# A change to a kernel

A Trainium2 kernel in Tile. Each change is traced through the code before it is run; then its result is given, and at the end why.

## The inputs

From the reference program:

~~~python
D_MODEL = 1024
BATCH = 1
SEQ = 512
DEPTH = 1
DEC_BATCH = 1
DEC_SEQ = 2048
PAST_LEN = 128
D_MIX = D_MODEL
D_A = D_MIX // 2
N_HEADS_A = 4
HEAD_A = D_A // N_HEADS_A
CHUNK_A = 128
D_B = D_MIX - D_A
N_HEADS_B = 4
HEAD_V_B = D_B // N_HEADS_B
D_K_B = D_B // 2
HEAD_K_B = D_K_B // N_HEADS_B
GATE_RANK = 16
GATE_NORMALIZER = 16.0
CHUNK_B = 64
EPS = 1e-6
SPLITS = [D_A, D_A, D_A, D_K_B, D_K_B, D_B, D_B, GATE_RANK, GATE_RANK]
D_IN = sum(SPLITS)
kernel_name = "hybrid_gmlp_gla_bidir_encoder"
_first_inputs = setup_inputs
_narrow_inputs = setup_inputs
_drawn_inputs = setup_inputs
def setup_inputs(seed: int = 0) -> dict:
    key = jax.random.key(seed)
    ks = jax.random.split(key, 16)
    f32 = jnp.float32
    nrm = lambda k, shape, scale: jax.random.normal(k, shape, f32) * scale
    return {
        "x_prompt": nrm(ks[0], (BATCH, SEQ, D_MODEL), 1.0),
        "x_sample": nrm(ks[1], (DEC_BATCH, DEC_SEQ, D_MODEL), 1.0),
        "norm_pre": 1.0 + nrm(ks[2], (DEPTH, D_MODEL), 0.02),
        "w_in": nrm(ks[3], (DEPTH, D_MODEL, D_IN), D_MODEL ** -0.5),
        "w_sp": nrm(ks[4], (DEPTH, N_HEADS_A, CHUNK_A, CHUNK_A), 0.5 * CHUNK_A ** -0.5),
        "b_sp": 1.0 + nrm(ks[5], (DEPTH, N_HEADS_A, CHUNK_A), 0.02),
        "g_v_a": 1.0 + nrm(ks[6], (DEPTH, D_A), 0.02),
        "w_gk_fwd": nrm(ks[7], (DEPTH, GATE_RANK, D_K_B), GATE_RANK ** -0.5),
        "b_gk_fwd": nrm(ks[8], (DEPTH, D_K_B), 0.01),
        "w_gk_bwd": nrm(ks[9], (DEPTH, GATE_RANK, D_K_B), GATE_RANK ** -0.5),
        "b_gk_bwd": nrm(ks[10], (DEPTH, D_K_B), 0.01),
        "g_norm_b": 1.0 + nrm(ks[11], (DEPTH, HEAD_V_B), 0.02),
        "w_out": nrm(ks[12], (DEPTH, D_MIX, D_MODEL), D_MIX ** -0.5),
        "norm_post": 1.0 + nrm(ks[13], (DEPTH, D_MODEL), 0.02),
    }
def setup_inputs(seed=0):
    import zlib
    import numpy as np
    out = dict(_first_inputs(seed))
    spreads = {}
    factors = {'b_sp': 33.92,
     'g_v_a': 63.549,
     'b_gk_fwd': 29.659,
     'b_gk_bwd': 27.66,
     'g_norm_b': 19.428,
     'norm_post': 11.011}
    for name, (base, spread) in spreads.items():
        noise = np.random.default_rng([zlib.crc32(name.encode()), seed]).standard_normal(out[name].shape)
        drawn = base * np.exp(spread * noise) if base else spread * noise
        out[name] = __import__('jax').numpy.asarray(drawn.astype(out[name].dtype))
    for name, factor in factors.items():
        out[name] = (out[name] * factor).astype(out[name].dtype)
    return out
def setup_inputs(seed=0):
    out = dict(_narrow_inputs(seed))
    wider = {'b_sp': 5.27, 'g_v_a': 5.45, 'g_norm_b': 5.3, 'norm_post': 3.1}
    for name, times in wider.items():
        mean = out[name].mean()
        out[name] = (mean + times * (out[name] - mean)).astype(out[name].dtype)
    return out
def setup_inputs(seed=0):
    import zlib
    import numpy as np
    out = dict(_drawn_inputs(seed))
    spreads = {}
    factors = {}
    for name, (base, spread) in spreads.items():
        noise = np.random.default_rng([zlib.crc32(name.encode()), seed]).standard_normal(out[name].shape)
        drawn = base * np.exp(spread * noise) if base else spread * noise
        out[name] = __import__('jax').numpy.asarray(drawn.astype(out[name].dtype))
    for name, factor in factors.items():
        out[name] = (out[name] * factor).astype(out[name].dtype)
    return out
~~~

## The kernel

This version passes the check below.

~~~python
from contextlib import ExitStack
import concourse.bass as bass
import concourse.tile as tile
from concourse import bass_isa, mybir
from concourse._compat import with_exitstack
from concourse.masks import make_identity
F32 = mybir.dt.float32
F32R = mybir.dt.float32r
F16 = mybir.dt.float16
I32 = mybir.dt.int32
AF = mybir.ActivationFunctionType
ALU = mybir.AluOpType
AX = mybir.AxisListType
P = 128
D = 1024
KC = 8
BT = 512
NB = 5
H = 4
DK = 64
EPS = 1e-6
GN = 16.0
COL_U, COL_V, COL_Z, COL_Q, COL_VB, COL_ZB, COL_LR = 0, 512, 1024, 1536, 2048, 2560, 3072
XS = 1024.0
WS = 16384.0
VS = 512.0
@with_exitstack
def tile_hybrid_gmlp_gla(ctx: ExitStack, tc: tile.TileContext, x_prompt, x_sample, norm_pre, w_in,
                         w_sp, b_sp, g_v_a, w_gk_fwd, b_gk_fwd, w_gk_bwd, b_gk_bwd, g_norm_b,
                         w_out, norm_post, y_prompt, y_sample):
    nc = tc.nc
    PSUM = bass.MemoryType.PSUM
    cp = ctx.enter_context(tc.tile_pool(name="const", bufs=1))
    wp = ctx.enter_context(tc.tile_pool(name="wpool", bufs=6))
    hp = ctx.enter_context(tc.tile_pool(name="hpool", bufs=2))
    bp = ctx.enter_context(tc.tile_pool(name="big", bufs=3))
    xp = ctx.enter_context(tc.tile_pool(name="xpool", bufs=2))
    tp = ctx.enter_context(tc.tile_pool(name="temps", bufs=1))
    sp = ctx.enter_context(tc.tile_pool(name="small", bufs=3))
    dp = ctx.enter_context(tc.tile_pool(name="scratch", bufs=1, space=bass.MemoryType.DRAM))
    pj = ctx.enter_context(tc.tile_pool(name="ps_proj", bufs=2, space=PSUM))
    pt = ctx.enter_context(tc.tile_pool(name="ps_tr", bufs=2, space=PSUM))
    psx = ctx.enter_context(tc.tile_pool(name="ps_sc", bufs=1, space=PSUM))
    po = ctx.enter_context(tc.tile_pool(name="ps_out", bufs=2, space=PSUM))
    def xrows(t, n):
        if t < 512:
            return x_prompt[0, t:t + n, :]
        return x_sample[0, t - 512:t - 512 + n, :]
    def yrows(t, n):
        if t < 512:
            return y_prompt[0, t:t + n, :]
        return y_sample[0, t - 512:t - 512 + n, :]
    scr = [dp.tile([P, 4, 5, BT], F32, name=f"scr{b}", tag=f"scr{b}") for b in range(NB)]
    ident = cp.tile([P, P], F32, name="ident")
    make_identity(nc, ident)
    neghalf = cp.tile([P, 4], F32, name="neghalf")
    nc.vector.memset(neghalf, -0.5)
    npre = cp.tile([P, KC], F32, name="npre")
    nc.sync.dma_start(out=npre, in_=norm_pre[0].rearrange("(k p) -> p k", p=P))
    anp = cp.tile([P, KC], F32, name="anp")
    nc.scalar.activation(anp, npre, AF.Abs)
    ones1 = cp.tile([1, P], F32, name="ones1")
    nc.vector.memset(ones1, 1.0)
    early, mains, aux, late = [], [], [], []
    def step(tasks, rev=False):
        for g in list(reversed(tasks) if rev else tasks):
            if next(g, "end") == "end":
                tasks.remove(g)
    def slot(main=None, new=(), first=(), rev=False, bg=0):
        early.extend(first)
        aux.extend(new)
        step(mains)
        step(early)
        step(aux, rev)
        work(bg)
        if main is not None:
            mains.append(main)
            next(main)
        for f in late:
            f()
        late.clear()
    hT = [None] * NB
    def x_square(xt, junk, name):
        ms = sp.tile([P, 1], F32, name=f"xms{name}", tag="xms", bufs=4)
        nc.scalar.activation(junk, xt, AF.Square, accum_out=ms)
        return ms
    def x_scale(ms):
        nc.vector.tensor_scalar(ms, ms, 1.0 / (D * XS * XS), EPS / (XS * XS), op0=ALU.mult, op1=ALU.add)
        nc.gpsimd.tensor_tensor(ms, ms, neghalf[:, 0:1], op=ALU.pow)
        return ms
    def x_split(b, i, xs, xt, ms):
        nc.scalar.activation(xs[:, 0, :], xt, AF.Copy, scale=ms)
        nc.vector.scalar_tensor_tensor(xs[:, 1, :], xt, ms, xs[:, 0, :], op0=ALU.mult, op1=ALU.subtract)
    def x_transpose(b, i, xs):
        for a in range(2):
            nc.sync.dma_start_transpose(out=hT[b][:, :, a, i * P:(i + 1) * P], in_=xs[:, a, :])
    def g_xprep(b, i, brief=False):
        xt = xp.tile([P, D], F32, name=f"x{b}_{i}", tag="x")
        nc.sync.dma_start(out=xt, in_=xrows(b * BT + i * P, P))
        yield
        xs = xp.tile([P, 2, D], F16, name=f"xs{b}_{i}", tag="x")
        ms = x_scale(x_square(xt, xs[:, 0, :], f"{b}_{i}"))
        if not brief:
            yield
        x_split(b, i, xs, xt, ms)
        yield
        if i == 0:
            hT[b] = hp.tile([P, KC, 2, BT], F16, name=f"hT{b}", tag="hT")
        x_transpose(b, i, xs)
    def x0_transpose(i, xt):
        trs = []
        for j in range(2):
            tr = pt.tile([P, 4, P], F32, name=f"xtr{i}_{j}", tag="tr")
            for k in range(4):
                nc.tensor.transpose(tr[:, k, :], xt[:, (4 * j + k) * P:(4 * j + k + 1) * P], ident)
            trs.append(tr)
        return trs
    def x0_hi(i, trs):
        for j in range(2):
            nc.scalar.activation(hT[0][:, 4 * j:4 * j + 4, 0, i * P:(i + 1) * P], trs[j], AF.Copy)
    def x0_lo(i, trs, j):
        nc.vector.tensor_tensor(hT[0][:, 4 * j:4 * j + 4, 1, i * P:(i + 1) * P], trs[j],
                                hT[0][:, 4 * j:4 * j + 4, 0, i * P:(i + 1) * P], op=ALU.subtract)
    def pow2_below(m2, name):
        nc.vector.tensor_scalar(m2, m2, 1e-30, None, op0=ALU.max)
        e = sp.tile([m2.shape[0], 1], F32, name=f"e_{name}", tag=f"s_e{m2.shape[0]}", bufs=2)
        nc.vector.tensor_scalar(e.bitcast(I32), m2.bitcast(I32), 0x7F800000, None, op0=ALU.bitwise_and)
        return e
    def row_bound(mx, name):
        nc.vector.tensor_tensor(mx, mx, anp, op=ALU.mult)
        m1 = sp.tile([P, 1], F32, name=f"m1_{name}", tag="s_m1", bufs=2)
        nc.vector.tensor_reduce(m1, mx, axis=AX.X, op=ALU.max)
        return m1
    def all_max(m1, name):
        m2 = sp.tile([P, 1], F32, name=f"m2_{name}", tag="s_m2", bufs=2)
        nc.gpsimd.partition_all_reduce(m2, m1, channels=P, reduce_op=bass_isa.ReduceOp.max)
        return m2
    def scales(e, name):
        inv = sp.tile([P, 1], F32, name=f"inv_{name}", tag="s_inv", bufs=2)
        nc.vector.reciprocal(inv, e)
        nps = sp.tile([P, KC], F32, name=f"nps_{name}", tag="s_nps", bufs=3)
        nc.vector.tensor_scalar(nps, npre, inv, WS, op0=ALU.mult, op1=ALU.mult)
        ev = cp.tile([P, 1], F32, name=f"ev_{name}")
        nc.vector.tensor_scalar(ev, e, 1.0 / (XS * WS), None, op0=ALU.mult)
        return nps, ev
    w_rows = w_in[0].rearrange("(k p) c -> p k c", p=P)
    def split_k(hi, lo, r, s):
        nc.scalar.activation(hi, r, AF.Copy, scale=s)
        nc.vector.scalar_tensor_tensor(lo, r, s, hi, op0=ALU.mult, op1=ALU.subtract)
    raws, rawt, W, EV, EVH = {}, {}, {}, {}, {}
    def wload(col, name, where, halves=(0, 1)):
        if 0 in halves:
            pool, tag = (wp, "W") if where == "W" else (hp, "hT")
            r = pool.tile([P, KC, 512], F32, name=f"raw_{name}", tag=tag)
            raws[name] = [r[:, k, :] for k in range(KC)]
            rawt[name] = r
        for j in halves:
            nc.sync.dma_start(out=rawt[name][:, 4 * j:4 * j + 4, :], in_=w_rows[:, 4 * j:4 * j + 4, col:col + 512])
    def g_wprep(name):
        mx = sp.tile([P, KC], F32, name=f"mx_{name}", tag="s_mx", bufs=2)
        pool, tag = (pt, "tr") if name == "zb" else (po, "ok")
        junk = pool.tile([P, 512], F32, name=f"absj_{name}", tag=tag)
        for k in range(0, KC, 2):
            nc.scalar.activation(junk, raws[name][k], AF.Abs, accum_out=mx[:, k:k + 1])
            if name == "zb" and k in (0, 4):
                nc.scalar.activation(junk, raws[name][k + 1], AF.Abs, accum_out=mx[:, k + 1:k + 2])
            else:
                nc.vector.tensor_reduce(mx[:, k + 1:k + 2], raws[name][k + 1], axis=AX.X, op=ALU.max,
                                        apply_absolute_value=True)
            yield
        m2 = all_max(row_bound(mx, name), name)
        yield
        nps, EV[name] = scales(pow2_below(m2, name), name)
        EVH[name] = cp.tile([P, 1], F32, name=f"evh_{name}")
        nc.gpsimd.tensor_scalar(EVH[name], EV[name], DK ** -0.5 if name == "qk" else 0.5, None, op0=ALU.mult)
        w = wp.tile([P, KC, 2, 512], F16, name=f"w_{name}", tag="W")
        W[name] = w
        pool_k = () if name == "zb" else (2, 5)
        for k in pool_k:
            nc.gpsimd.tensor_tensor(raws[name][k], raws[name][k], nps[:, k:k + 1].to_broadcast([P, 512]), op=ALU.mult)
        if pool_k:
            yield
        for n, k in enumerate([k for k in range(KC) if k not in pool_k]):
            split_k(w[:, k, 0, :], w[:, k, 1, :], raws[name][k], nps[:, k:k + 1])
            yield
            if pool_k and n % 3 == 2:
                k = pool_k[n // 3]
                nc.scalar.activation(w[:, k, 0, :], raws[name][k], AF.Copy)
                nc.gpsimd.tensor_tensor(w[:, k, 1, :], raws[name][k], w[:, k, 0, :], op=ALU.subtract)
                yield
    background = []
    def work(n):
        for _ in range(n):
            while background and next(background[0], "end") == "end":
                background.pop(0)
    def load_lr():
        raws["lr"] = tp.tile([P, KC, 32], F32, name="raw_lr", tag="ga")
        nc.sync.dma_start(out=raws["lr"], in_=w_rows[:, :, COL_LR:COL_LR + 32])
    def g_wprep_lr():
        r = raws["lr"]
        mx = sp.tile([P, KC], F32, name="mx_lr", tag="s_mx", bufs=2)
        nc.vector.tensor_reduce(mx, r, axis=AX.X, op=ALU.max, apply_absolute_value=True)
        m2 = all_max(row_bound(mx, "lr"), "lr")
        yield
        nps, EV["lr"] = scales(pow2_below(m2, "lr"), "lr")
        w = cp.tile([P, KC, 64], F16, name="w_lr")
        W["lr"] = w
        nc.vector.tensor_tensor(r, r, nps.rearrange("p (k o) -> p k o", o=1).to_broadcast([P, KC, 32]), op=ALU.mult)
        nc.scalar.activation(w[:, :, 0:32], r, AF.Copy)
        nc.vector.tensor_tensor(w[:, :, 32:64], r, w[:, :, 0:32], op=ALU.subtract)
    C = {}
    def load_consts():
        C["wsp_raw"] = tp.tile([P, H, P], F32, name="wsp_raw", tag="pr")
        nc.sync.dma_start(out=C["wsp_raw"], in_=w_sp[0].rearrange("h i j -> i h j"))
        C["gk_raw"] = tp.tile([16, 2, H, DK], F32, name="gk_raw", tag="kt")
        nc.sync.dma_start(out=C["gk_raw"][:, 0], in_=w_gk_fwd[0].rearrange("r (h d) -> r h d", d=DK))
        nc.sync.dma_start(out=C["gk_raw"][:, 1], in_=w_gk_bwd[0].rearrange("r (h d) -> r h d", d=DK))
        bgk = C["bgk"] = cp.tile([P, H], F32, name="bgk")
        nc.sync.dma_start(out=bgk[0:64], in_=b_gk_fwd[0].rearrange("(h p) -> p h", p=DK))
        nc.sync.dma_start(out=bgk[64:128], in_=b_gk_bwd[0].rearrange("(h p) -> p h", p=DK))
        bsp = C["bsp"] = cp.tile([P, H, P], F32, name="bsp")
        nc.sync.dma_start(out=bsp, in_=b_sp[0].partition_broadcast(P))
        gv = C["gv"] = cp.tile([P, H], F32, name="gv")
        nc.sync.dma_start(out=gv, in_=g_v_a[0].rearrange("(h p) -> p h", p=P))
        gnorm = C["gnorm"] = cp.tile([P, 1], F32, name="gnorm")
        nc.sync.dma_start(out=gnorm, in_=g_norm_b[0].rearrange("(p o) -> p o", o=1))
    def g_consts():
        jlec = cp.tile([P, P], F32, name="jlec")
        nc.gpsimd.memset(jlec, 1.0)
        nc.gpsimd.affine_select(out=jlec, in_=jlec, compare_op=ALU.is_ge, fill=0.0, base=0,
                                pattern=[[1, P]], channel_multiplier=-1)
        C["jmask"] = jlec.bitcast(I32).rearrange("p (o c) -> p o c", o=1).to_broadcast([P, H, P])
        C["smask"] = smask = cp.tile([P, 2 * BT], F16, name="smask")
        nc.gpsimd.memset(smask, 1.0)
        nc.gpsimd.memset(smask.rearrange("p (c t) -> p c t", t=P)[:, :, 0:1], 0.0)
        gk_hi = tp.tile([16, 2, H, DK], F32R, name="gk_hi", tag="ob")
        nc.scalar.activation(gk_hi, C["gk_raw"], AF.Copy)
        gk_lo = tp.tile([16, 2, H, DK], F32R, name="gk_lo", tag="S")
        nc.gpsimd.tensor_tensor(gk_lo, C["gk_raw"], gk_hi.bitcast(F32), op=ALU.subtract)
        wgs = tp.tile([P, H, 2, DK], F32, name="wgs", tag="t3")
        nc.gpsimd.memset(wgs, 0.0)
        yield
        for d in range(2):
            for j, part in enumerate((gk_hi, gk_lo, gk_hi)):
                r0 = 64 * d + 16 * j
                nc.sync.dma_start(out=wgs[r0:r0 + 16, :, d, :], in_=part[:, d].bitcast(F32))
        yield
        wg = C["wg"] = cp.tile([P, H, 2, DK], F32R, name="wg")
        nc.vector.tensor_copy(wg, wgs)
    def g_consts_sp():
        m_sp = sp.tile([P, 1], F32, name="m_sp", tag="s_m1", bufs=2)
        nc.vector.tensor_reduce(m_sp, C["wsp_raw"], axis=AX.XY, op=ALU.max, apply_absolute_value=True)
        m2 = all_max(m_sp, "sp")
        yield
        e_sp = pow2_below(m2, "sp")
        s_sp = sp.tile([P, 1], F32, name="s_sp", tag="s_inv", bufs=2)
        nc.vector.reciprocal(s_sp, e_sp)
        nc.vector.tensor_scalar(s_sp, s_sp, WS, None, op0=ALU.mult)
        nc.vector.tensor_scalar(C["gv"], C["gv"], e_sp, 1.0 / (WS * VS), op0=ALU.mult, op1=ALU.mult)
        wtr = pt.tile([P, H, P], F32, name="wtr", tag="tr")
        def mm():
            for h in range(H):
                nc.tensor.transpose(wtr[:, h, :], C["wsp_raw"][:, h, :], ident)
        late.append(mm)
        yield
        wspT = C["wspT"] = cp.tile([P, H, 2, P], F16, name="wspT")
        split_k(wspT[:, :, 0, :], wspT[:, :, 1, :], wtr, s_sp)
    ab = cp.tile([P, 2, 4 * NB, H], F32, name="ab")
    wst = cp.tile([P, 4 * NB, H], F32, name="wst")
    U = cp.tile([P, H, P], F32, name="U")
    def proj_tok(b, i, w, name):
        ps = pj.tile([P, 512], F32, name=name, tag="pj")
        n = 0
        for k in range(KC):
            for a, c in ((0, 0), (0, 1), (1, 0)):
                nc.tensor.matmul(ps, lhsT=hT[b][:, k, a, i * P:(i + 1) * P], rhs=w[:, k, c, :],
                                 start=(n == 0), stop=(n == 3 * KC - 1))
                n += 1
        return ps
    def proj_ch(b, w, col, name):
        ps = pj.tile([P, 512], F32, name=name, tag="pj")
        n = 0
        for k in range(KC):
            for a, c in ((0, 0), (1, 0), (0, 1)):
                nc.tensor.matmul(ps, lhsT=w[:, k, c, col:col + P], rhs=hT[b][:, k, a, :],
                                 start=(n == 0), stop=(n == 3 * KC - 1))
                n += 1
        return ps
    va = [None] * NB
    vb = [None] * NB
    QE = [None] * NB
    KE = [None] * NB
    lrs = [None] * NB
    ev_v = [None, None]
    def v_stats(b, i, ps, tag):
        v = tp.tile([P, 512], F32, name=f"vf{b}_{i}", tag=tag)
        for j in range(2):
            hs = slice(256 * j, 256 * (j + 1))
            nc.scalar.activation(v[:, hs], ps[:, hs], AF.Gelu_apprx_tanh, scale=ev_v[j])
        st = sp.tile([P, 6], F32, name=f"vst{b}_{i}", tag="vst")
        nc.vector.bn_stats(st, v)
        mv = sp.tile([P, 2], F32, name=f"vmv{b}_{i}", tag="vmv", bufs=4)
        nc.vector.bn_aggr(mv, st)
        rs = sp.tile([P, 1], F32, name=f"vrs{b}_{i}", tag="vrs", bufs=4)
        nc.vector.tensor_scalar(rs, mv[:, 1:2], 1.0 / (VS * VS), EPS / (VS * VS), op0=ALU.mult, op1=ALU.add)
        nc.gpsimd.tensor_tensor(rs, rs, neghalf[:, 0:1], op=ALU.pow)
        return v, mv, rs
    def v_split(b, i, v, mv, rs):
        if i == 0:
            va[b] = tp.tile([P, 4, 2, 512], F16, name=f"va{b}", tag="va")
        nc.vector.tensor_scalar(v, v, mv[:, 0:1], rs, op0=ALU.subtract, op1=ALU.mult)
        hi, lo = va[b][:, i, 0, :], va[b][:, i, 1, :]
        nc.scalar.activation(hi, v, AF.Copy)
        nc.gpsimd.tensor_tensor(lo, v, hi, op=ALU.subtract)
    def g_v(b, i):
        ps = proj_tok(b, i, W["v"], f"pv{b}_{i}")
        yield
        v = v_stats(b, i, ps, ("gu", "th")[i % 2])
        yield
        v_split(b, i, *v)
    gus = {}
    def g_u(b, h):
        pu = proj_ch(b, W["u"], h * P, f"pu{b}_{h}")
        yield
        gus[b, h] = tp.tile([P, BT], F32, name=f"gu{b}_{h}", tag=("gu", "gm", "ga", "gs")[h] if b == 0 else "gu")
        nc.scalar.activation(gus[b, h], pu, AF.Gelu_apprx_tanh, scale=EV["u"])
    def g_z(b, h):
        pz = proj_ch(b, W["z"], h * P, f"pz{b}_{h}")
        yield
        th = tp.tile([P, 4, P], F32, name=f"th{b}_{h}", tag="th")
        t = th.rearrange("p c t -> p (c t)")
        nc.scalar.activation(t, pz, AF.Tanh, scale=EVH["z"])
        nc.vector.scalar_tensor_tensor(t, t, 1.0, pz, op0=ALU.add, op1=ALU.mult)
        nc.gpsimd.tensor_tensor(t, t, gus[b, h], op=ALU.mult)
        sv = pt.tile([P, 4, P], F32, name=f"sv{b}_{h}", tag="tr")
        def mm():
            for i in range(4):
                for n, (a, c) in enumerate(((0, 0), (0, 1), (1, 0))):
                    nc.tensor.matmul(sv[:, i, :], lhsT=va[b][:, i, a, h * P:(h + 1) * P], rhs=C["wspT"][:, h, c, :],
                                     start=(n == 0), stop=(n == 2))
        late.append(mm)
        yield
        t3 = tp.tile([P, 4, P], F32, name=f"t3{b}_{h}", tag="t3")
        nc.vector.scalar_tensor_tensor(t3, sv, C["gv"][:, h:h + 1],
                                       C["bsp"][:, h:h + 1, :].to_broadcast([P, 4, P]), op0=ALU.mult, op1=ALU.add)
        nc.vector.scalar_tensor_tensor(t3, th, EVH["z"], t3, op0=ALU.mult, op1=ALU.mult)
        yield
        nc.sync.dma_start(out=scr[b][:, :, 4, h * P:(h + 1) * P], in_=t3)
    def g_zb(b, i):
        ps = proj_tok(b, i, W["zb"], f"pzb{b}_{i}")
        yield
        th = tp.tile([P, BT], F32, name=f"tb{b}_{i}", tag=("t3", "kt")[i % 2])
        nc.scalar.activation(th, ps, AF.Tanh, scale=EVH["zb"])
        nc.vector.scalar_tensor_tensor(th, th, 1.0, ps, op0=ALU.add, op1=ALU.mult)
        yield
        nc.sync.dma_start(out=scr[b][:, i, 2, :], in_=th)
    def g_vb(b, i):
        ps = proj_tok(b, i, W["vb"], f"pvb{b}_{i}")
        yield
        if i == 0:
            vb[b] = bp.tile([P, 4, 512], F32, name=f"vb{b}", tag="big8")
        nc.scalar.activation(vb[b][:, i, :], ps, AF.Copy, scale=EV["vb"])
    def g_qk(b, c):
        ps = proj_ch(b, W["qk"], c * P, f"pqk{b}_{c}")
        yield
        dst = QE[b] if c < 2 else KE[b]
        s = EVH["qk"] if c < 2 else EV["qk"]
        for hh in range(2):
            h = 2 * (c % 2) + hh
            for d in range(2):
                o = dst[64 * d:64 * d + 64, h, :]
                nc.vector.scalar_tensor_tensor(o, ps[64 * hh:64 * hh + 64, :], s[64 * d:64 * d + 64], o,
                                               op0=ALU.mult, op1=ALU.mult)
        yield
        if c == 1:
            for i in range(4):
                nc.sync.dma_start(out=scr[b][:, i, 1, :].rearrange("p (h t) -> p h t", t=P),
                                  in_=QE[b][:, :, i * P:(i + 1) * P])
    def g_lr(b):
        plr = pt.tile([P, 4, 64], F32, name=f"plr{b}", tag="tr")
        def mm():
            for i in range(4):
                for k in range(KC):
                    for a in range(2):
                        n = 64 if a == 0 else 32
                        nc.tensor.matmul(plr[:, i, 0:n], lhsT=hT[b][:, k, a, i * P:(i + 1) * P],
                                         rhs=W["lr"][:, k, 0:n], start=(k == 0 and a == 0),
                                         stop=(k == KC - 1 and a == 1))
        late.append(mm)
        yield
        t = tp.tile([P, 4, 2, 2, 16], F32, name=f"lrt{b}", tag="gm")
        nc.scalar.activation(t.rearrange("p i a d r -> p i (a d r)"), plr, AF.Copy, scale=EV["lr"])
        l = tp.tile([P, 4, 2, 16], F32, name=f"lrl{b}", tag="ga")
        nc.vector.tensor_tensor(l, t[:, :, 0], t[:, :, 1], op=ALU.add)
        sk = tp.tile([P, 4, 2, 4, 16], F32, name=f"lrk{b}", tag="gs")
        nc.gpsimd.memset(sk[:, :, :, 3, :], 0.0)
        nc.vector.tensor_copy(sk[:, :, :, 0, :].bitcast(F32R), l)
        nc.gpsimd.tensor_copy(sk[:, :, :, 1, :], sk[:, :, :, 0, :])
        nc.vector.tensor_tensor(sk[:, :, :, 2, :].bitcast(F32R), l, sk[:, :, :, 0, :], op=ALU.subtract)
        tr = pt.tile([P, 4, P], F32, name=f"lrtr{b}", tag="tr")
        def tr_mm():
            for i in range(4):
                nc.tensor.transpose(tr[:, i, :], sk[:, i].rearrange("p d g r -> p (d g r)"), ident)
        late.append(tr_mm)
        yield
        o = tp.tile([P, 4, P], F32R, name=f"lr{b}", tag="lrs")
        nc.scalar.activation(o[0:64], tr[0:64], AF.Copy)
        nc.vector.tensor_copy(o[64:128, :, ::-1], tr[64:128])
        lrs[b] = o
    def g_gates(b):
        A = QE[b] = bp.tile([P, H, BT], F32, name=f"QE{b}", tag="big8")
        M = KE[b] = bp.tile([P, H, BT], F32, name=f"KE{b}", tag="big8")
        def gate(h):
            ps = pt.tile([P, 512], F32, name=f"pg{b}_{h}", tag="tr")
            def mm():
                nc.tensor.matmul(ps, lhsT=C["wg"][:, h].rearrange("p g d -> p (g d)"),
                                 rhs=lrs[b].rearrange("p c t -> p (c t)"), start=True, stop=True)
            late.append(mm)
            return ps
        def evac(h, ps):
            bias = C["bgk"][:, h:h + 1]
            nc.scalar.activation(A[:, h, :], ps, AF.Abs, bias=bias)
            nc.vector.tensor_scalar(M[:, h, :], ps, bias, 0.0, op0=ALU.add, op1=ALU.min)
        pg = [gate(0), gate(1)]
        yield
        evac(0, pg[0])
        evac(1, pg[1])
        pg = [gate(2), gate(3)]
        yield
        evac(2, pg[0])
        evac(3, pg[1])
        nc.scalar.activation(A, A, AF.Exp, scale=-1.0)
        yield
        nc.scalar.activation(A, A, AF.Ln, bias=1.0)
        yield
        Av = A.rearrange("p h (c t) -> p h c t", t=P)
        Mv = M.rearrange("p h (c t) -> p h c t", t=P)
        for h in (0, 2):
            nc.vector.tensor_tensor(M[:, h:h + 2], A[:, h:h + 2], M[:, h:h + 2], op=ALU.subtract)
            nc.vector.tensor_tensor_scan(A[:, h:h + 2].rearrange("p h t -> p (h t)"), C["smask"],
                                         M[:, h:h + 2].rearrange("p h t -> p (h t)"), 0.0, op0=ALU.mult, op1=ALU.add)
            if h == 0:
                yield
        mid = Av[:, :, :, 63:64]
        for h in (0, 2):
            nc.gpsimd.tensor_tensor(Mv[64:128, h:h + 2], Av[64:128, h:h + 2, :, ::-1],
                                    mid[64:128, h:h + 2].to_broadcast([64, 2, 4, P]), op=ALU.subtract)
        nc.vector.tensor_tensor(Mv[0:64], Av[0:64], mid[0:64].to_broadcast([64, H, 4, P]), op=ALU.subtract)
        abv = ab[:, :, 4 * b:4 * b + 4, :].rearrange("p a c (h o) -> p a h c o", o=1)
        nc.vector.tensor_copy(abv[:, 0], mid)
        nc.vector.tensor_tensor(abv[:, 1], Av[:, :, :, 127:128], mid, op=ALU.subtract)
        yield
        nc.scalar.activation(A, M, AF.Exp, scale=-1.0 / GN)
        nc.scalar.activation(M, M, AF.Exp, scale=1.0 / GN)
        abb = ab[:, :, 4 * b:4 * b + 4, :]
        nc.scalar.activation(abb, abb, AF.Exp, scale=-1.0 / GN)
        g0 = 4 * b + (1 if b < 2 else 0)
        g1 = 4 * b + 4
        nc.vector.tensor_tensor(wst[0:64, g0:g1, :], ab[0:64, 0, g0:g1, :], ab[0:64, 1, g0 - 1:g1 - 1, :],
                                op=ALU.mult)
        if b == 0:
            nc.vector.tensor_tensor(wst[64:128, 0:3, :], ab[64:128, 0, 0:3, :], ab[64:128, 1, 1:4, :], op=ALU.mult)
        if b == NB - 1:
            nc.vector.tensor_tensor(wst[64:128, 4:19, :], ab[64:128, 0, 4:19, :], ab[64:128, 1, 5:20, :],
                                    op=ALU.mult)
    def decay_row(rows, g):
        n = rows.stop - rows.start
        return wst[rows, g, :].rearrange("p (h o) -> p h o", o=1).to_broadcast([n, H, P])
    PE_TR = (3, 18, 19)
    def g_gla(b, i):
        g = 4 * b + i
        first = g in (0, 4)
        f, r = slice(0, 64), slice(64, 128)
        tk = slice(i * P, (i + 1) * P)
        X = psx.tile([P, H, P], F32, name=f"X{g}", tag="X")
        Y = psx.tile([P, H, P], F32, name=f"Y{g}", tag="Y")
        kt = tp.tile([P, H, P], F32, name=f"kt{g}", tag="kt")
        on_pe = g in PE_TR
        tr = pt.tile([P, H, P], F32, name=f"ktr{g}", tag="tr") if on_pe else None
        def k_transpose(q):
            d = slice(32 * q, 32 * q + 32)
            for c in range(4):
                nc.vector.transpose(out=kt[32 * c:32 * c + 32, :, d],
                                    in_=KE[b][d, :, i * P + 32 * c:i * P + 32 * c + 32])
        def mm():
            for h in range(H):
                nc.tensor.matmul(X[:, h, :], lhsT=KE[b][f, h, tk], rhs=QE[b][f, h, tk], start=True, stop=True)
                nc.tensor.matmul(Y[:, h, :], lhsT=KE[b][r, h, tk], rhs=QE[b][r, h, tk], start=True, stop=True)
            if on_pe:
                for h in range(H):
                    nc.tensor.transpose(tr[:, h, :], KE[b][:, h, tk], ident)
        late.append(mm)
        if not on_pe:
            k_transpose(0)
            k_transpose(1)
        yield
        pr = tp.tile([P, H, P], F32, name=f"pr{g}", tag="pr")
        nc.scalar.activation(pr, Y, AF.Copy)
        nc.vector.copy_predicated(pr, C["jmask"], X)
        if on_pe:
            nc.scalar.activation(kt, tr, AF.Copy)
        else:
            k_transpose(2)
            k_transpose(3)
        yield
        S = tp.tile([P, H, P], F32, name=f"S{g}", tag="S")
        if first:
            nc.gpsimd.memset(S[f], 0.0)
        else:
            nc.gpsimd.tensor_tensor(S[f], U[f], decay_row(f, g), op=ALU.mult)
        kv = po.tile([P, H, P], F32, name=f"kv{g}", tag="ok")
        o = po.tile([P, H, P], F32, name=f"o{g}", tag="ok")
        def kv_mm():
            for h in range(H):
                nc.tensor.matmul(kv[:, h, :], lhsT=kt[:, h, :], rhs=vb[b][:, i, h * P:(h + 1) * P],
                                 start=True, stop=True)
            for h in range(H):
                nc.tensor.matmul(o[:, h, :], lhsT=pr[:, h, :], rhs=vb[b][:, i, h * P:(h + 1) * P],
                                 start=True, stop=True)
        late.append(kv_mm)
        yield
        if first:
            nc.vector.tensor_copy(U[f], kv[f])
        else:
            nc.vector.tensor_tensor(U[f], kv[f], S[f], op=ALU.add)
        nc.scalar.activation(S[r], kv[r], AF.Copy)
        ob = tp.tile([P, H, P], F32, name=f"ob{g}", tag="ob")
        nc.scalar.activation(ob, o, AF.Copy)
        yield
        nc.sync.dma_start(out=scr[b][:, i, 3, :], in_=S)
        nc.sync.dma_start(out=scr[b][:, i, 0, :], in_=ob)
    wo = {}
    npost = []
    R3 = {}
    def g_wout(n, half, j):
        r = xp.tile([P, 2, 512], F32, name=f"wor{n}_{half}_{j}", tag="x")
        k0 = 4 * half + 2 * j
        nc.sync.dma_start(out=r, in_=w_out[0].rearrange("(k p) c -> p k c", p=P)[:, k0:k0 + 2, n * 512:(n + 1) * 512])
        yield
        if j == 0:
            wo[n, half] = wp.tile([P, 4, 2, 512], F32R, name=f"wo{n}_{half}", tag="W")
        w = wo[n, half]
        hi, lo = w[:, 2 * j:2 * j + 2, 0, :], w[:, 2 * j:2 * j + 2, 1, :]
        if half == 0:
            nc.scalar.activation(hi, r, AF.Copy)
            nc.vector.tensor_tensor(lo, r, hi.bitcast(F32), op=ALU.subtract)
        else:
            nc.scalar.activation(hi, r, AF.Copy, scale=C["gnorm"])
            nc.vector.scalar_tensor_tensor(lo, r, C["gnorm"], hi.bitcast(F32), op0=ALU.mult, op1=ALU.subtract)
    def g_npost():
        for n in range(2):
            t = tp.tile([P, 512], F32, name=f"npost{n}", tag=("lrs", "gs")[n])
            nc.sync.dma_start(out=t, in_=norm_post[0, n * 512:(n + 1) * 512].partition_broadcast(P))
            npost.append(t)
        yield
    order = [3, 2, 1, 0] + list(range(4 * NB - 1, 3, -1))
    NT = len(order)
    def g_out(t, brief=False):
        g = order[t]
        b, i = g // 4, g % 4
        last = g in (3, 4 * NB - 1)
        if t % 3 == 1:
            L = wp.tile([P, 5, 512], F32, name=f"L{g}", tag="W")
        else:
            L = hp.tile([P, 5, 512], F32, name=f"L{g}", tag="hT")
        nc.sync.dma_start(out=L, in_=scr[b][:, i])
        yield
        if not brief:
            yield
        r = slice(64, 128)
        kvb = L[r, 3, :].rearrange("p (h e) -> p h e", e=P)
        if last:
            nc.vector.tensor_copy(U[r], kvb)
            nc.vector.memset(kvb, 0.0)
        else:
            tmp = tp.tile([P, H, P], F32, name=f"ub{g}", tag="ga")
            nc.vector.tensor_tensor(tmp[r], U[r], decay_row(r, g), op=ALU.mult)
            if g not in (0, 4):
                nc.vector.tensor_tensor(U[r], tmp[r], kvb, op=ALU.add)
            nc.scalar.activation(kvb, tmp[r], AF.Copy)
        ps = po.tile([P, H, P], F32, name=f"oi{g}", tag="ok")
        def mm():
            for h in range(H):
                nc.tensor.matmul(ps[:, h, :], lhsT=L[:, 1, h * P:(h + 1) * P], rhs=L[:, 3, h * P:(h + 1) * P],
                                 start=True, stop=True)
        late.append(mm)
        yield
        o = L[:, 0, :].rearrange("p (h e) -> p h e", e=P)
        nc.vector.tensor_tensor(o, o, ps, op=ALU.add)
        sq = tp.tile([P, H, P], F32, name=f"sq{g}", tag="gm")
        ms = sp.tile([P, H], F32, name=f"oms{g}", tag="oms")
        for h in range(H):
            nc.scalar.activation(sq[:, h, :], o[:, h, :], AF.Square, accum_out=ms[:, h:h + 1])
        if not brief:
            yield
        nc.vector.tensor_scalar(ms, ms, 1.0 / P, EPS, op0=ALU.mult, op1=ALU.add)
        nc.gpsimd.tensor_tensor(ms, ms, neghalf, op=ALU.pow)
        OT = R3["OT"][:, t % 2]
        oa = L[:, 4, :].rearrange("p (k t) -> p k t", t=P)
        nc.scalar.activation(OT[:, 0:4, 0, :], oa, AF.Copy)
        nc.vector.tensor_tensor(OT[:, 0:4, 1, :], oa, OT[:, 0:4, 0, :].bitcast(F32), op=ALU.subtract)
        nc.vector.tensor_scalar(ms, ms, EVH["zb"], None, op0=ALU.mult)
        for h in range(H):
            nc.vector.scalar_tensor_tensor(o[:, h, :], o[:, h, :], ms[:, h:h + 1], L[:, 2, h * P:(h + 1) * P],
                                           op0=ALU.mult, op1=ALU.mult)
        ot = tp.tile([P, H, P], F32, name=f"ot{g}", tag="ot")
        for q in range(4):
            for c in range(4):
                nc.vector.transpose(out=ot[32 * c:32 * c + 32, :, 32 * q:32 * q + 32],
                                    in_=o[32 * q:32 * q + 32, :, 32 * c:32 * c + 32])
        yield
        nc.scalar.activation(OT[:, 4:8, 0, :], ot, AF.Copy)
        nc.gpsimd.tensor_tensor(OT[:, 4:8, 1, :], ot, OT[:, 4:8, 0, :].bitcast(F32), op=ALU.subtract)
    ys = {}
    def g_main(t, n):
        g = order[t]
        OT = R3["OT"][:, t % 2]
        ps = pj.tile([P, 512], F32, name=f"py{g}_{n}", tag="pj")
        parts = 2 if (t, n) == (NT - 1, 1) else 1
        cols = [slice(j * 512 // parts, (j + 1) * 512 // parts) for j in range(parts)]
        pss = [ps, psx.tile([P, 512], F32, name="py_end", tag="X") if parts > 1 else None]
        for cs, bank in zip(cols, pss):
            m = 0
            for k in range(KC):
                w = wo[n, k // 4]
                for a, c in ((0, 0), (0, 1), (1, 0)):
                    nc.tensor.matmul(bank[:, cs], lhsT=OT[:, k, a, :], rhs=w[:, k % 4, c, cs],
                                     start=(m == 0), stop=(m == 3 * KC - 1))
                    m += 1
        if n == 0:
            if t == 0:
                R3["xres"] = tp.tile([P, 2, D], F32, name="xres", tag="va")
            nc.sync.dma_start(out=R3["xres"][:, t % 2, :], in_=xrows(g * P, P))
        yield
        if n == 0:
            ys[g] = (xp.tile([P, D], F32, name=f"y{g}", tag="x"), sp.tile([P, 3], F32, name=f"yms{g}", tag="yms"))
        y, ms = ys[g]
        junk = tp.tile([P, 512], F16, name=f"junk{g}_{n}", tag="gu")
        for j, cs in enumerate(cols):
            nc.scalar.activation(junk[:, cs], pss[j][:, cs], AF.Square, accum_out=ms[:, n + j:n + j + 1])
            nc.vector.tensor_tensor(y[:, n * 512:(n + 1) * 512][:, cs], pss[j][:, cs], npost[n][:, cs], op=ALU.mult)
            if j:
                nc.vector.tensor_tensor(ms[:, 0:1], ms[:, 0:1], ms[:, 1:2], op=ALU.add)
        if n == 0:
            return
        r = sp.tile([P, 1], F32, name=f"yr{g}", tag="yr")
        nc.vector.tensor_tensor(r, ms[:, 0:1], ms[:, parts:parts + 1], op=ALU.add)
        nc.vector.tensor_scalar(r, r, 1.0 / D, EPS, op0=ALU.mult, op1=ALU.add)
        nc.gpsimd.tensor_tensor(r, r, neghalf[:, 0:1], op=ALU.pow)
        if t < NT - 1:
            yield
        for n in range(2):
            cs = slice(n * 512, (n + 1) * 512)
            nc.vector.scalar_tensor_tensor(y[:, cs], y[:, cs], r, R3["xres"][:, t % 2, cs], op0=ALU.mult, op1=ALU.add)
            if t == NT - 1:
                nc.sync.dma_start(out=yrows(g * P, P)[:, cs], in_=y[:, cs])
        if t < NT - 1:
            yield
            nc.sync.dma_start(out=yrows(g * P, P), in_=y)
    ctx.enter_context(tc.manual_schedule())
    hT[0] = hp.tile([P, KC, 2, BT], F16, name="hT0", tag="hT")
    W["v"] = wp.tile([P, KC, 2, 512], F16, name="w_v", tag="W")
    x01 = []
    rawv = []
    def load_v(j):
        r = bp.tile([P, KC, 256], F32, name=f"raw_v{j}", tag="big8")
        for k in (0, 4):
            nc.sync.dma_start(out=r[:, k:k + 4, :], in_=w_rows[:, k:k + 4, COL_V + 256 * j:COL_V + 256 * (j + 1)])
        rawv.append(r)
    def load_x(i):
        xt = xp.tile([P, D], F32, name=f"x0_{i}", tag="x")
        nc.sync.dma_start(out=xt, in_=xrows(i * P, P))
        x01.append(xt)
    load_x(0)
    load_v(0)
    load_x(1)
    x23 = bp.tile([P, 2, D], F32, name="x23", tag="big8")
    nc.sync.dma_start(out=x23, in_=x_prompt[0, 2 * P:4 * P, :].rearrange("(i p) c -> p i c", p=P))
    xs0 = [x01[0], x01[1], x23[:, 0, :], x23[:, 1, :]]
    load_v(1)
    load_lr()
    wload(COL_ZB, "zb", "W", (0,))
    def sq0(i):
        return x_square(xs0[i].rearrange("p (k c) -> p k c", c=P), hT[0][:, :, 0, i * P:(i + 1) * P], f"0_{i}")
    def maxv(j, k, mx):
        nc.vector.tensor_reduce(mx[:, k:k + 4], rawv[j][:, k:k + 4, :], axis=AX.X, op=ALU.max,
                                apply_absolute_value=True)
    pv = [po.tile([P, 512], F32, name="pv0_0", tag="ok"), po.tile([P, 512], F32, name="pv0_1", tag="ok"),
          psx.tile([P, 512], F32, name="pv0_2", tag="X"), psx.tile([P, 512], F32, name="pv0_3", tag="Y")]
    def v0_mm(i, j, k):
        cs = slice(256 * j, 256 * (j + 1))
        for n, (a, c) in enumerate(((0, 0), (0, 1), (1, 0))):
            nc.tensor.matmul(pv[i][:, cs], lhsT=hT[0][:, k, a, i * P:(i + 1) * P], rhs=W["v"][:, k, c, cs],
                             start=(k == 0 and n == 0), stop=(k == KC - 1 and n == 2))
    def v0_split(j, k, nps):
        cs = slice(256 * j, 256 * (j + 1))
        split_k(W["v"][:, k, 0, cs], W["v"][:, k, 1, cs], rawv[j][:, k, :], nps[:, k:k + 1])
    ms0 = x_scale(sq0(0))
    mx = sp.tile([P, KC], F32, name="mx_v0", tag="s_mx", bufs=2)
    maxv(0, 0, mx)
    nc.scalar.activation(xs0[0], xs0[0], AF.Copy, scale=ms0)
    t0 = x0_transpose(0, xs0[0])
    maxv(0, 4, mx)
    x0_hi(0, t0)
    m1 = row_bound(mx, "v0")
    tm = pv[3][0:1, 0:P]
    nc.tensor.transpose(tm, m1, ident)
    x0_lo(0, t0, 0)
    ms1 = sq0(1)
    m2 = sp.tile([1, 1], F32, name="m2_v0", tag="s_m21", bufs=1)
    nc.vector.tensor_reduce(m2, tm, axis=AX.X, op=ALU.max)
    e1 = pow2_below(m2, "v0")
    eb = pv[3][:, 256:257]
    nc.tensor.matmul(eb, lhsT=ones1, rhs=e1, start=True, stop=True)
    x0_lo(0, t0, 1)
    e0 = sp.tile([P, 1], F32, name="e_v0", tag="s_e128", bufs=2)
    nc.vector.tensor_copy(e0, eb)
    nps, ev_v[0] = scales(e0, "v0")
    x_scale(ms1)
    ms2 = sq0(2)
    nc.vector.tensor_scalar(xs0[1], xs0[1], ms1, None, op0=ALU.mult)
    x_scale(ms2)
    for k in range(KC):
        v0_split(0, k, nps)
        v0_mm(0, 0, k)
        if k == 3:
            t1 = x0_transpose(1, xs0[1])
    def x0_split(i, ms):
        xs = xp.tile([P, 2, D], F16, name=f"xs0_{i}", tag="x")
        x_split(0, i, xs, xs0[i], ms)
        x_transpose(0, i, xs)
    x0_split(2, ms2)
    ms3 = sq0(3)
    x0_hi(1, t1)
    x_scale(ms3)
    x0_lo(1, t1, 0)
    x0_lo(1, t1, 1)
    for k in range(KC):
        v0_mm(1, 0, k)
    x0_split(3, ms3)
    wload(COL_ZB, "zb", "W", (1,))
    load_consts()
    wload(COL_VB, "vb", "W")
    mx = sp.tile([P, KC], F32, name="mx_v1", tag="s_mx", bufs=2)
    for k in range(4, KC):
        nc.scalar.activation(W["v"][:, k, 0, 256:512], rawv[1][:, k, :], AF.Abs, accum_out=mx[:, k:k + 1])
    maxv(1, 0, mx)
    m2 = all_max(row_bound(mx, "v1"), "v1")
    nps, ev_v[1] = scales(pow2_below(m2, "v1"), "v1")
    for i in (2, 3):
        for k in range(KC):
            v0_mm(i, 0, k)
    for k in range(KC):
        v0_split(1, k, nps)
    lrw = g_wprep_lr()
    next(lrw)
    background.append(g_wprep("zb"))
    work(4)
    next(lrw, None)
    work(1)
    consts = g_consts()
    next(consts)
    next(consts)
    def v1_mm(i):
        for k in range(KC):
            v0_mm(i, 1, k)
    work(8)
    vst = []
    for i in range(4):
        v1_mm(i)
        if i < 2:
            vst.append(v_stats(0, i, pv[i], ("gu", "th")[i]))
    def g_v0_stats():
        for i in (2, 3):
            vst.append(v_stats(0, i, pv[i], ("S", "ob")[i - 2]))
        yield
    def g_v0_split(i):
        yield
        if i > 1:
            yield
        v_split(0, i, *vst[i])
    b = 0
    aux.extend([consts] + [g_v0_split(i) for i in range(4)])
    early.append(g_lr(b))
    slot()
    wload(COL_Q, "qk", "hT")
    wload(COL_U, "u", "W")
    background.extend(g_wprep(name) for name in ("vb", "qk", "u", "z"))
    slot(g_zb(b, 0), new=[g_v0_stats()], bg=1)
    slot(g_zb(b, 1), first=[g_gates(b)], bg=5)
    slot(g_zb(b, 2), bg=4)
    slot(g_zb(b, 3), bg=4)
    slot(g_vb(b, 0), bg=4)
    slot(g_vb(b, 1), new=[g_consts_sp()], bg=5)
    slot(g_vb(b, 2), bg=6)
    wload(COL_Z, "z", "hT")
    slot(g_vb(b, 3), bg=2)
    slot(g_qk(b, 0), bg=2)
    slot(g_qk(b, 2), bg=3)
    slot(g_qk(b, 1), bg=6)
    slot(g_qk(b, 3), bg=5)
    slot(g_u(b, 0), new=[g_gla(b, 0)], bg=3)
    slot(g_u(b, 1), new=[g_xprep(1, 0)], bg=3)
    slot(g_u(b, 2), new=[g_gla(b, 1)], bg=3)
    slot(g_u(b, 3), new=[g_xprep(1, 1)], bg=4)
    slot(g_z(b, 0), new=[g_gla(b, 2)])
    slot(g_z(b, 1), new=[g_xprep(1, 2)])
    slot(g_z(b, 2), new=[g_gla(b, 3)])
    slot(g_z(b, 3), new=[g_xprep(1, 3, brief=True)])
    for b in range(1, NB):
        units = ([g_v(b, i) for i in range(4)] + [g_zb(b, i) for i in range(4)] + [g_vb(b, i) for i in range(4)]
                 + [g_qk(b, c) for c in (0, 2, 1, 3)] + [f(b, h) for h in range(H) for f in (g_u, g_z)])
        extra = {}
        gates = {0: [g_lr(b)], 4: [g_gates(b)]}
        if b == 1:
            gates = {3: [g_lr(b)], 6: [g_gates(b)]}
        def at(s, *gens):
            extra.setdefault(s, []).extend(gens)
        for i, s in enumerate((16, 18, 20, 22)):
            at(s, g_gla(b, i))
        if b < NB - 1:
            for i, s in enumerate((1, 6, 11, 15)):
                at(s, g_xprep(b + 1, i))
        else:
            for s, (n, half, j) in ((4, (0, 0, 0)), (5, (0, 0, 1)), (8, (0, 1, 0)), (9, (0, 1, 1)),
                                    (22, (1, 0, 0)), (22, (1, 0, 1)), (23, (1, 1, 0)), (23, (1, 1, 1))):
                at(s, g_wout(n, half, j))
            at(14, g_npost())
            at(17, g_out(0))
            at(19, g_out(1))
        for s, u in enumerate(units):
            if b == NB - 1 and s == 17:
                R3["OT"] = wp.tile([P, 2, KC, 2, P], F32R, name="OT", tag="W")
            slot(u, new=extra.get(s, ()), first=gates.get(s, ()))
    for s in range(2 * NT):
        t, n = s // 2, s % 2
        new = []
        if s == 0:
            new = [g_out(2, brief=True), g_out(3)]
        elif n == 0 and t + 3 < NT:
            new = [g_out(t + 3)]
        slot(g_main(t, n), new=new, rev=s > 2)
    for _ in range(4):
        slot()
_INS = ["x_prompt", "x_sample", "norm_pre", "w_in", "w_sp", "b_sp", "g_v_a", "w_gk_fwd", "b_gk_fwd",
        "w_gk_bwd", "b_gk_bwd", "g_norm_b", "w_out", "norm_post"]
_OUTS = [((1, 512, 1024), "float32"), ((1, 2048, 1024), "float32")]
def kernel(**inputs):
    import numpy as _np
    import concourse.bacc as _bacc
    import concourse.tile as _tile
    from concourse import mybir as _mybir
    from concourse.bass_utils import run_bass_kernel_spmd as _run
    nc = _bacc.Bacc("TRN2", target_bir_lowering=False, num_devices=1)
    arrays, args = {}, []
    for name in _INS:
        a = _np.ascontiguousarray(inputs[name])
        arrays[f"in_{name}_dram"] = a
        args.append(nc.dram_tensor(f"in_{name}_dram", a.shape, _mybir.dt.from_np(a.dtype), kind="ExternalInput").ap())
    for i, (shape, dtype) in enumerate(_OUTS):
        dt = _mybir.dt.from_np(_np.dtype(dtype))
        args.append(nc.dram_tensor(f"out_{i}_dram", shape, dt, kind="ExternalOutput").ap())
    with _tile.TileContext(nc) as tc:
        tile_hybrid_gmlp_gla(tc, *args)
    r = _run(nc, [arrays], core_ids=[0])
    got = tuple(r.results[0][f"out_{i}_dram"] for i in range(len(_OUTS)))
    return got
~~~

## The check

Each version is built for the chip and then run in the instruction-level simulator with its race detector on. The run must end, and the outputs must be finite and agree with the reference within bounds. A version can fail by a data race, a semaphore race, a deadlock, NaN or inf, wrong values, a read of memory that it has not written, or a refusal by the build. The simulator fills memory that was never written with NaN and refuses most reads of bytes that still belong to an earlier tile. Tile gives a tile its slot at its first write; tiles of one tag take their slots in the order in which the code first writes them, while other ready work may be reordered; a deadlock over slots is found when the kernel is built. The race detector takes semaphore waits and drains, with what follows from them, as order. Queue order serves between TensorE's matmuls and transposes, except in the row-tile case below; on another engine it does not order a compute instruction's write after an earlier compute instruction's read, whatever the distance. It also counts as data races, when nothing orders them, two engines on one PSUM bank and 32-partition quadrant, reads included; two matmuls from different row tiles of one tiling mode into one bank and quadrant; and two Pool instructions in which different Q7 cores both read or both write the same 16 partitions, the cores being counted from each operand's start partition. A wait on an engine's compute instruction covers its earlier compute instructions. Most reads of SBUF or PSUM bytes last written under another tensor's name are refused, padding included.

## Change 1, to the kernel above

~~~diff
--- before.py
+++ after.py
@@ -66,10 +66,10 @@
         for g in list(reversed(tasks) if rev else tasks):
             if next(g, "end") == "end":
                 tasks.remove(g)
-    def slot(main=None, new=(), first=(), rev=False, bg=0):
+    def slot(main=None, new=(), first=(), rev=False, mrev=False, bg=0):
         early.extend(first)
         aux.extend(new)
-        step(mains)
+        step(mains, mrev)
         step(early)
         step(aux, rev)
         work(bg)
@@ -555,7 +555,9 @@
         yield
     order = [3, 2, 1, 0] + list(range(4 * NB - 1, 3, -1))
     NT = len(order)
-    def g_out(t, brief=False):
+    OT_PE = ()
+    def g_out(t, waits=(2, 1, 1, 1, 1)):
+        waits = iter(waits)
         g = order[t]
         b, i = g // 4, g % 4
         last = g in (3, 4 * NB - 1)
@@ -564,8 +566,7 @@
         else:
             L = hp.tile([P, 5, 512], F32, name=f"L{g}", tag="hT")
         nc.sync.dma_start(out=L, in_=scr[b][:, i])
-        yield
-        if not brief:
+        for _ in range(next(waits)):
             yield
         r = slice(64, 128)
         kvb = L[r, 3, :].rearrange("p (h e) -> p h e", e=P)
@@ -578,39 +579,52 @@
             if g not in (0, 4):
                 nc.vector.tensor_tensor(U[r], tmp[r], kvb, op=ALU.add)
             nc.scalar.activation(kvb, tmp[r], AF.Copy)
+        for _ in range(next(waits)):
+            yield
         ps = po.tile([P, H, P], F32, name=f"oi{g}", tag="ok")
         def mm():
             for h in range(H):
                 nc.tensor.matmul(ps[:, h, :], lhsT=L[:, 1, h * P:(h + 1) * P], rhs=L[:, 3, h * P:(h + 1) * P],
                                  start=True, stop=True)
         late.append(mm)
-        yield
+        for _ in range(next(waits)):
+            yield
         o = L[:, 0, :].rearrange("p (h e) -> p h e", e=P)
         nc.vector.tensor_tensor(o, o, ps, op=ALU.add)
         sq = tp.tile([P, H, P], F32, name=f"sq{g}", tag="gm")
         ms = sp.tile([P, H], F32, name=f"oms{g}", tag="oms")
         for h in range(H):
             nc.scalar.activation(sq[:, h, :], o[:, h, :], AF.Square, accum_out=ms[:, h:h + 1])
-        if not brief:
-            yield
         nc.vector.tensor_scalar(ms, ms, 1.0 / P, EPS, op0=ALU.mult, op1=ALU.add)
         nc.gpsimd.tensor_tensor(ms, ms, neghalf, op=ALU.pow)
+        for _ in range(next(waits)):
+            yield
         OT = R3["OT"][:, t % 2]
         oa = L[:, 4, :].rearrange("p (k t) -> p k t", t=P)
-        nc.scalar.activation(OT[:, 0:4, 0, :], oa, AF.Copy)
-        nc.vector.tensor_tensor(OT[:, 0:4, 1, :], oa, OT[:, 0:4, 0, :].bitcast(F32), op=ALU.subtract)
         nc.vector.tensor_scalar(ms, ms, EVH["zb"], None, op0=ALU.mult)
         for h in range(H):
             nc.vector.scalar_tensor_tensor(o[:, h, :], o[:, h, :], ms[:, h:h + 1], L[:, 2, h * P:(h + 1) * P],
                                            op0=ALU.mult, op1=ALU.mult)
-        ot = tp.tile([P, H, P], F32, name=f"ot{g}", tag="ot")
-        for q in range(4):
-            for c in range(4):
-                nc.vector.transpose(out=ot[32 * c:32 * c + 32, :, 32 * q:32 * q + 32],
-                                    in_=o[32 * q:32 * q + 32, :, 32 * c:32 * c + 32])
-        yield
-        nc.scalar.activation(OT[:, 4:8, 0, :], ot, AF.Copy)
-        nc.gpsimd.tensor_tensor(OT[:, 4:8, 1, :], ot, OT[:, 4:8, 0, :].bitcast(F32), op=ALU.subtract)
+        nc.scalar.activation(OT[:, 0:4, 0, :], oa, AF.Copy)
+        nc.gpsimd.tensor_tensor(OT[:, 0:4, 1, :], oa, OT[:, 0:4, 0, :].bitcast(F32), op=ALU.subtract)
+        if t in OT_PE:
+            ot = pt.tile([P, H, P], F32, name=f"otr{g}", tag="tr")
+            def tr_mm():
+                for h in range(H):
+                    nc.tensor.transpose(ot[:, h, :], o[:, h, :], ident)
+            late.append(tr_mm)
+        else:
+            ot = tp.tile([P, H, P], F32, name=f"ot{g}", tag="ot")
+            for q in range(4):
+                for c in range(4):
+                    nc.vector.transpose(out=ot[32 * c:32 * c + 32, :, 32 * q:32 * q + 32],
+                                        in_=o[32 * q:32 * q + 32, :, 32 * c:32 * c + 32])
+            nc.scalar.activation(OT[:, 4:8, 0, :], ot, AF.Copy)
+        for _ in range(next(waits)):
+            yield
+        if t in OT_PE:
+            nc.scalar.activation(OT[:, 4:8, 0, :], ot, AF.Copy)
+        nc.vector.tensor_tensor(OT[:, 4:8, 1, :], ot, OT[:, 4:8, 0, :].bitcast(F32), op=ALU.subtract)
     ys = {}
     def g_main(t, n):
         g = order[t]
@@ -836,10 +850,14 @@
         t, n = s // 2, s % 2
         new = []
         if s == 0:
-            new = [g_out(2, brief=True), g_out(3)]
-        elif n == 0 and t + 3 < NT:
-            new = [g_out(t + 3)]
-        slot(g_main(t, n), new=new, rev=s > 2)
+            new = [g_out(2, (1, 1, 1, 0, 1)), g_out(3, (1, 1, 1, 1, 1))]
+        elif s == 2:
+            new = [g_out(4, (2, 0, 1, 1, 1))]
+        elif n == 1 and 5 <= t + 4 < NT:
+            new = [g_out(t + 4)]
+        if s == 1:
+            next(aux[-2])
+        slot(g_main(t, n), new=new, mrev=s > 2)
     for _ in range(4):
         slot()
 _INS = ["x_prompt", "x_sample", "norm_pre", "w_in", "w_sp", "b_sp", "g_v_a", "w_gk_fwd", "b_gk_fwd",
~~~

### Trace

1. Hunks in diff order.
   - `slot` gains `mrev`, passed to `step(mains, mrev)`.
   - `g_out` takes five waits in place of `brief`, and its work splits into load, U update, `oi` matmul (PSUM tag "ok"), normalise, split/transpose, and last split.
   - The low half of `OT[:, 0:4]` moves from VectorE to GpSimd, and that of `OT[:, 4:8]` moves from GpSimd to VectorE.
   - An `OT_PE` path on PSUM tag "tr" is added.
   - The final loop starts `g_out` at other trips and adds `next(aux[-2])`. The tags touched include "W", "hT", "ga", "gm", "ot", "ok", and the OT halves.

2. Stage times. Call the stages A (load L), B (U), C (`oi` matmul), D (add, squares), E (OT high, `OT[:, 0:4]` low, ot), F (`OT[:, 4:8]` low). The last batch has slots 0 to 23, then M0 to M39. With (2,1,1,1,1):
   - `g_out(0)`, added at 17: A17, B19, C20, D21, E22, F23.
   - `g_out(1)`, added at 19: A19, B21, C22, D23, E M0, F M1.
   - `g_out(2)` is loaded at M0. Before M1, the last two aux entries are still the two added at M0, since neither ends there, so `aux[-2]` is `g_out(2)`. That gives B before M1, C M1, D and E M2, F M3.
   - `g_out(3)`: A M0, B M1, C M2, D M3, E M4, F M5.
   - `g_out(4)`: A M2, B and C M4, D M5, E M6, F M7.
   - For t>=5: A M(2t-7), B M(2t-5), C M(2t-4), D M(2t-3), E M(2t-2), F M(2t-1). The start test `5 <= t + 4 < NT` covers 5 to 19 once each, the last at M31.

3. Is OT complete before use? `g_main(t, 0)` issues at M(2t). F falls at M3 for t=2, M5 for 3, M7 for 4, and M(2t-1) afterwards. F(0) is at 23 and F(1) at M1. Every one precedes its matmul.
   Is it overwritten early? E(t) writes half t%2, whose previous reader `g_main(t-2, 1)` issues at M(2t-3). E(2)=M2 against M1, E(3)=M4 against M3, E(19)=M36 against M35. Closed both ways.

4. U order. The B stages run 19, 21, before M1, M1, M4, M5, M7, and so on, strictly in `order`. Tile 19 resets U through `last` at M4, before tile 18 decays it at M5. C always follows B, so the `kvb` rows read by the matmul are the rewritten ones.

5. Scratch rows. Tile 19 is read by A(4) at M2. `g_gla(4, 3)` starts at 22, and its fifth segment, the two stores, lands at M2. It stands ahead of `g_out(4)` in aux, and aux is no longer reversed. `g_z(4, 3)` stores row 4 at M2 through `step(mains)`, which runs before aux; `mrev=s > 2` is false there. All five rows are written before the load in code order.

6. L slots. L uses "W" when t%3 is 1.
   - L4 is loaded at M2; L1's last read is E(1) at M0. L7 is at M7, after E(4)=M6. L10 is at M13, after E(7)=M12.
   - In "hT" (two slots), L2 and L3 at M0 follow L0 (E at 22) and hT4 (last matmul at 23). L5 at M3 follows E(2)=M2, L6 at M5 follows E(3)=M4, L8 at M9 follows E(5)=M8, and L9 at M11 follows E(6)=M10.
   F reads only `ot` and OT, so it holds no L.
   The rest of "W" holds four `wo` tiles and OT, making six with one L.

7. PSUM tag "ok", two slots. At slot 20, `g_out(0)` stage C queues `oi3`, and `g_gla(4, 1)` queues `kv17` and `o17`: three tiles in one round of `late`. Does that lock?
   - The aux order gives `oi3`, `kv17`, `o17`. `o17` on TensorE waits for `oi3`, freed by `nc.vector.tensor_tensor(o, o, ps, op=ALU.add)` at slot 21.
   - Before that add, VectorE has `g_z(4, 1)`'s `t3`, whose `sv` matmuls were put in `late` first, and nothing that needs `o17` or later TensorE work.
   - `pr18` on ScalarE waits for the reader of `pr17`, the `o17` matmul, but comes later than the add and the add does not need it. No cycle.
   At slot 22, `oi2`, `kv18`, `o18` repeat the pattern. The add D(1) at 23 follows F(0), which needs only ScalarE and VectorE work of slot 22, and `g_z(4, 2)`'s `sv`, queued first. No cycle.

8. Can the builder take a first write coded ahead of the releasing reader at all? The printed kernel has that shape: `kt` has one slot, `g_gla(4, 1)` writes its `kt` by `k_transpose(0)` at slot 18, while `g_gla(4, 0)`'s `kv_mm`, reading the old `kt`, is only emitted from `late` afterwards. The wait spans two engines there also, so what matters is the absence of a cycle, shown in step 7.

9. Later "ok" rounds. M0 has `kv19` and `o19`, read at M1 by `g_gla(4, 3)` ahead of C(2), which emits in M1's `late`. C(3) is at M2 with D(2) at M2, C(4) at M4 after D(3)=M3, and C(5) at M6 after D(4)=M5. At most two are live.

10. Single-slot temps. `ot` is written at E and last read at F: F(0)=23 before E(1)=M0, F(1)=M1 before E(2)=M2, F(2)=M3 before E(3)=M4. `sq` lives inside D, `ub` inside B. `ms` has three slots and spans D to E only.

11. Reversed mains. At M(2t+3), `g_main(t+1, 0)` evacuates before `g_main(t, 1)` scales. Its new y tile in tag "x" needs y(t-1) stored, which happened at M(2t+2). `xres` half t%2 is reloaded at M(2t), after its read at M(2t-1). Both "pj" banks are read in the slot after their matmuls, before the next main. The four tail slots carry the last store and `g_main(19, 1)`.

12. Operands. The moved GpSimd subtraction reads L and OT, both SBUF, so the rule that GpSimd has no PSUM access is respected. The VectorE subtraction reads SBUF `ot`, since `OT_PE = ()` leaves the PSUM branch dead. All begin at partition 0, so no two SBUF inputs start in different quadrants. The formulae and rounding types are unchanged: high by ScalarE copy, low by fp32 subtraction.

13. Weighing. No fault was found. The riskiest access is `o17`'s first write in the full "ok" tag at slot 20, closed by the add in stage D, which depends on nothing queued behind it. A slot deadlock at build is the remaining doubt; the forecast is a pass.

Verdict before the run: it passes the check (chance of passing: 87 in 100).

### Result

The version passed the check.

## Why change 1 passed

A near version deadlocked:

~~~text
DeadlockException: Deadlock detected!
Tile th0_1_1597 (needed by I-1598, InstActivation from kernel.py::335) is waiting for a slot of tag 'th' of pool 'temps' (bufs=1); all of that tag's slots are held by th0_0_1536.
Tile ktr3_1621 (needed by I-1675, InstMatmult from kernel.py::494) is waiting for a slot of tag 'tr' of pool 'ps_tr' (bufs=2); all of that tag's slots are held by sv0_0_1540, sv0_1_1601.
If the tiles on a line above must be live at the same time, raise bufs= for their tag or give some of them another tag.
  line 882, in kernel: with _tile.TileContext(nc) as tc:
~~~

From that version to this one:

~~~diff
--- before.py
+++ after.py
@@ -67,13 +67,10 @@
             if next(g, "end") == "end":
                 tasks.remove(g)
-    def slot(main=None, new=(), first=(), rev=False, auxfirst=False, bg=0):
+    def slot(main=None, new=(), first=(), rev=False, mrev=False, bg=0):
         early.extend(first)
         aux.extend(new)
-        if auxfirst:
-            step(aux, rev)
-        step(mains, True)
+        step(mains, mrev)
         step(early)
-        if not auxfirst:
-            step(aux, rev)
+        step(aux, rev)
         work(bg)
         if main is not None:
@@ -854,10 +851,12 @@
         new = []
         if s == 0:
-            new = [g_out(2, (1, 0, 1, 0, 1)), g_out(3, (1, 1, 1, 1, 1))]
+            new = [g_out(2, (1, 1, 1, 0, 1)), g_out(3, (1, 1, 1, 1, 1))]
         elif s == 2:
             new = [g_out(4, (2, 0, 1, 1, 1))]
         elif n == 1 and 5 <= t + 4 < NT:
             new = [g_out(t + 4)]
-        slot(g_main(t, n), new=new, auxfirst=s == 1, rev=s == 1)
+        if s == 1:
+            next(aux[-2])
+        slot(g_main(t, n), new=new, mrev=s > 2)
     for _ in range(4):
         slot()
~~~

The easiest break is the one-slot tag "th". In the slot that starts `g_z(0, 2)`, `g_z(0, 1)` first writes `th0_1` while `g_z(0, 0)` still has to read `th0_0` in its `t3` product. `step(mains, mrev)` with `mrev=False` runs the older generator first, so VectorE gets that read before the `scalar_tensor_tensor` on `th0_1`.

The near version had `step(mains, True)` everywhere. The newer generator went first: the activation I-1598 needs `th0_1`, whose slot `th0_0` holds. The message names that wait. The other half is likely that VectorE's operation on `th0_1` stands ahead of the `t3` operations that would release `th0_0` and `sv0_0`. That fits `ktr3`, started in the same slot, finding both "tr" slots held by `sv0_0` and `sv0_1`. `auxfirst` was false there.

Now `mrev=s > 2` reverses only later trips. `g_z(4, 3)` makes its last resume at s=2, so no `g_z` is reversed. For `g_main`, reversal at M(2t+3) writes y(t+1) after y(t-1) was stored at M(2t+2), within the two "x" slots. The deciding rule is the task's slot rule (slot at first write, tag order kept) applied to the code's issue order; the message shows the wait.

On a chip. No chip run of this version is shown, and a pass in the simulator leaves that open.

The trace in hindsight. The forecast was right. The "ok" counts of steps 7 and 9 and the reversed order of step 11 decided it. The stage times, L slots, OT halves and `ot` intervals recount as written. The gap is in coverage. Step 11 tests reversal only for `g_main`, and step 5 notes `mrev` false at M2 only for the scratch store. No step asks what the default order protects in `g_z`, where the near version locked, and step 13 names `o17` as riskiest instead. Step 8 leans partly on the passing kernel's `kt` shape, but the cycle argument of step 7 carries it. The pass settles the slot-deadlock doubt at build.

To carry over. When a change alters the order in which staged generators resume, check for every generator in that list that the last reader of each single-slot tile is still issued before the next tile's first write, if that is on the reader's engine, and before the work on the reader's engine that depends on that write.
